# A change to a kernel

A Trainium2 kernel in raw Bass. Each change is traced through the code before it is run; then its result is given, and at the end why.

## The inputs

From the reference program:

~~~python
D_MODEL = 1024
BATCH = 1
SEQ = 512
DEPTH = 1
DEC_BATCH = 1
DEC_SEQ = 512
PAST_LEN = 128
MIX_WIDTH = D_MODEL
MLA_WIDTH = MIX_WIDTH // 2
POOL_WIDTH = MIX_WIDTH - MLA_WIDTH
N_HEADS = 8
QK_NOPE_DIM = 64
QK_ROPE_DIM = 32
QK_HEAD_DIM = QK_NOPE_DIM + QK_ROPE_DIM
V_HEAD_DIM = MLA_WIDTH // N_HEADS
Q_LORA_RANK = D_MODEL // 4
KV_LORA_RANK = D_MODEL // 8
ROPE_THETA = 10000.0
Q_BLOCK = 128
POOL_WINDOWS = (2, 4, 8, 16)
N_POOL_GROUPS = len(POOL_WINDOWS)
POOL_GROUP_DIM = POOL_WIDTH // N_POOL_GROUPS
IN_WIDTH = Q_LORA_RANK + KV_LORA_RANK + QK_ROPE_DIM + POOL_WIDTH
D_FF = 2816
CONV_WIDTH = 3
PLE_DIM = 256
EPS = 1e-6
kernel_name = 'hybrid_mla_pool_encoder'
_drawn_inputs = setup_inputs
def setup_inputs(seed: int = 0) -> dict:
    key = jax.random.key(seed)
    ks = jax.random.split(key, 24)
    f32 = jnp.float32
    def nrm(k, shape, fan_in):
        return jax.random.normal(k, shape, f32) * (fan_in ** -0.5)
    def gain(k, shape):
        return 1.0 + 0.05 * jax.random.normal(k, shape, f32)
    L = DEPTH
    return {
        'x_prompt': jax.random.normal(ks[0], (BATCH, SEQ, D_MODEL), f32),
        'x_sample': jax.random.normal(ks[1], (DEC_BATCH, DEC_SEQ, D_MODEL), f32),
        'p_prompt': jax.random.normal(ks[2], (DEPTH, BATCH, SEQ, PLE_DIM), f32),
        'p_sample': jax.random.normal(ks[3], (DEPTH, DEC_BATCH, DEC_SEQ, PLE_DIM), f32),
        'norm1': gain(ks[4], (L, D_MODEL)),
        'w_in': nrm(ks[5], (L, D_MODEL, IN_WIDTH), D_MODEL),
        'q_a_norm': gain(ks[6], (L, Q_LORA_RANK)),
        'w_q_b': nrm(ks[7], (L, Q_LORA_RANK, N_HEADS, QK_HEAD_DIM), Q_LORA_RANK),
        'kv_a_norm': gain(ks[8], (L, KV_LORA_RANK)),
        'w_kv_b': nrm(ks[9], (L, KV_LORA_RANK, N_HEADS, QK_NOPE_DIM + V_HEAD_DIM), KV_LORA_RANK),
        'pool_w': nrm(ks[10], (L, N_POOL_GROUPS, POOL_GROUP_DIM, POOL_GROUP_DIM), POOL_GROUP_DIM),
        'pool_scale': gain(ks[11], (L, POOL_WIDTH)),
        'w_out': nrm(ks[12], (L, MIX_WIDTH, D_MODEL), MIX_WIDTH),
        'norm2': gain(ks[13], (L, D_MODEL)),
        'w_up': nrm(ks[14], (L, D_MODEL, 2 * D_FF), D_MODEL),
        'conv_w': nrm(ks[15], (L, CONV_WIDTH, 2 * D_FF), CONV_WIDTH),
        'conv_b': 0.02 * jax.random.normal(ks[16], (L, 2 * D_FF), f32),
        'w_down': nrm(ks[17], (L, D_FF, D_MODEL), D_FF),
        'norm3': gain(ks[18], (L, D_MODEL)),
        'w_ple_gate': nrm(ks[19], (L, D_MODEL, D_MODEL), D_MODEL),
        'b_ple_gate': 0.02 * jax.random.normal(ks[20], (L, D_MODEL), f32),
        'w_ple_proj': nrm(ks[21], (L, PLE_DIM, D_MODEL), PLE_DIM),
        'final_norm': gain(ks[22], (D_MODEL,)),
    }
def setup_inputs(seed=0):
    import zlib
    import numpy as np
    out = dict(_drawn_inputs(seed))
    spreads = {}
    factors = {'q_a_norm': 8.0,
     'kv_a_norm': 8.0,
     'conv_b': 18.047,
     'norm3': 200.0,
     'b_ple_gate': 200.0,
     'pool_scale': 8.0,
     'norm2': 6.879,
     'p_prompt': 2.794,
     'p_sample': 2.796,
     'w_ple_gate': 3.976,
     'w_ple_proj': 2.785}
    for name, (base, spread) in spreads.items():
        noise = np.random.default_rng([zlib.crc32(name.encode()), seed]).standard_normal(out[name].shape)
        drawn = base * np.exp(spread * noise) if base else spread * noise
        out[name] = __import__('jax').numpy.asarray(drawn.astype(out[name].dtype))
    for name, factor in factors.items():
        out[name] = (out[name] * factor).astype(out[name].dtype)
    return out
~~~

## The kernel

This version passes the check below. Parts that the changes do not touch are left out, as marked.

~~~python
from contextlib import ExitStack
import numpy as np
import concourse.bass as bass
from concourse import mybir
F32 = mybir.dt.float32
F32R = mybir.dt.float32r
ACT = mybir.ActivationFunctionType
ALU = mybir.AluOpType
AX_X = mybir.AxisListType.X
P = 128
D = 1024
S = 512
NSEQ = 2
KT = D // P
TT = S // P
Q_RANK, KV_RANK, ROPE, NOPE, V_DIM, HEADS = 256, 128, 32, 64, 64, 8
HEAD = NOPE + ROPE
POOL_WINDOWS = (2, 4, 8, 16)
PAD = 8
UB = S + 2 * PAD
FF = 2816
FT = FF // P
NPAIR = FT // 2
EPS = 1e-6
N1 = 4 * 2 * FT
N2, N3, GQ = N1 + KT, N1 + 2 * KT, N1 + 3 * KT
GKV, PSC, BG = GQ + 2, GQ + 3, GQ + 7
# ... lines 28 to 34 stand in the diff
        def sb(name, shape, dt=F32):
            return ctx.enter_context(nc.sbuf_tensor(name, shape, dt))
        def sem(name):
            return ctx.enter_context(nc.semaphore(name))
        XT = sb("XT", [P, NSEQ * KT * S])
        XH = sb("XH", [P, NSEQ, KT, S], F32R)
        XL = sb("XL", [P, NSEQ, KT, S], F32R)
        xt = XT[:, :].rearrange("p (s k t) -> p s k t", s=NSEQ, k=KT)
        R = sb("R", [P, NSEQ, S])
        ident = sb("ident", [P, P])
        ones = sb("ones", [P, P])
        par = sb("par", [P, NPAR])
        WR = sb("WR", [P, 2, KT, P])
        WH = sb("WH", [P, 2, KT, P], F32R)
        WL = sb("WL", [P, 2, KT, P], F32R)
        diag = sb("diag", [P, TT, P])
        edge = sb("edge", [P, 4, 2 * PAD])
        V_COL, R_COL, SSX, NB, RS, RC, FS, FV, FR, HALF, CP = 0, 40, 80, 88, 92, 96, 100, 116, 124, 132, 140
        col = sb("col", [P, CP + 32])
        SF = sb("SF", [P, 5124])
        with ExitStack() as tail:
            TL = tail.enter_context(nc.sbuf_tensor("TL", [P, 4 * D], F32))
        GHL = sb("GHL", [P, 2, 2, NSEQ, S], F32R)
        WDHL = sb("WDHL", [P, 2, 2, D], F32R)
        CHL = sb("CHL", [P, 2, 3, NSEQ, S], F32R)
# ... lines 60 to 62 left out
        SQT = SF[:, 1028:1540]
# ... lines 64 to 73 left out
        QTMP = SQT
        QH, QL = GHL[:, 0], GHL[:, 1]
        KH = WDHL[:, 0].rearrange("p h (s t) -> p h s t", s=NSEQ)
# ... lines 77 to 86 stand in the diff
        PLH = WDHL[:, 0].rearrange("p k (a m) -> p a k m", m=P)
        PLL = WDHL[:, 1].rearrange("p k (a m) -> p a k m", m=P)
        PH, PL = CHL[:, 0], CHL[:, 1]
        gain_row = TL[:, 0:D]
# ... lines 91 to 96 stand in the diff
        win_in = [sem(f"win_in{i}") for i in range(2)]
# ... lines 98 to 104 stand in the diff
        w_hi, w_lo, rot_done = sem("w_hi"), sem("w_lo"), sem("rot_done")
        consts_set, par_tr, par_copied = sem("consts_set"), sem("par_tr"), sem("par_copied")
        x_tr, x_hi, x_split, x_sq = sem("x_tr"), sem("x_hi"), sem("x_split"), sem("x_sq")
        v_ready, col_ready, diag_ready, rb_ready = sem("v_ready"), sem("col_ready"), sem("diag_ready"), sem("rb_ready")
        r_copied, sq_ready, ss_ready = sem("r_copied"), sem("sq_ready"), sem("ss_ready")
        acc_ready, acc_free = sem("acc_ready"), sem("acc_free")
        kr_step, kr_ready, kr_hi, kr_done = sem("kr_step"), sem("kr_ready"), sem("kr_hi"), sem("kr_done")
# ... lines 112 to 117 left out
        k_hi, k_lo = sem("k_hi"), sem("k_lo")
        s_ready, max_ready, exp_done, rc_ready, p_norm = (sem(n) for n in (
            "s_ready", "max_ready", "exp_done", "rc_ready", "p_norm"))
        p_tr, pt_ready, o_ready, o_hi, o_lo = (sem(n) for n in ("p_tr", "pt_ready", "o_ready", "o_hi", "o_lo"))
        wo_ready, x2_ready, sq_mul, sq_sum = sem("wo_ready"), sem("x2_ready"), sem("sq_mul"), sem("sq_sum")
        sq_zero = sem("sq_zero")
        x2_hi, x2_lo = sem("x2_hi"), sem("x2_lo")
# ... lines 125 to 132 stand in the diff
            "gate_ready", "ple_ready", "gz_ready", "sig_ready", "gp_ready", "x4_ready"))
        f_tr, f_sq, f_sum, f_v, f_r, f_out = (sem(n) for n in ("f_tr", "f_sq", "f_sum", "f_v", "f_r", "f_out"))
        block = ctx.enter_context(nc.Block())
        def slot(n):
            return n % 2
        def f_bank(g):
            return ps[[2, 3, 6, 7, 2, 3, 6, 7, 2, 3, 6, 7, 0, 1, 4, 5][g]]
        def mm3(pe, out, wh, wl, xh, xl, first, last):
            pe.matmul(out, wh, xh, start=first, stop=False)
            pe.matmul(out, wh, xl, start=False, stop=False)
            return pe.matmul(out, wl, xh, start=False, stop=last)
        def split_w_hi(act, n, free, count, cols=KT, base=0):
# ... lines 145 to 147 left out
        def split_w_lo(dve, n, count, cols=KT, base=0):
            dve.wait_ge(w_hi, count + 1)
            dve.tensor_tensor(WL[:, slot(n), base:cols, :], WR[:, slot(n), base:cols, :],
                              WH[:, slot(n), base:cols, :].bitcast(F32), ALU.subtract).then_inc(w_lo, 1)
# ... lines 152 to 181 left out
        def wtile(v):
            return v.rearrange("(k p) m -> p k m", p=P)
        @block.sync
        def _(sp):
# ... lines 186 to 217 left out
            for s in range(NSEQ):
                if s == 0:
                    for n in range(T_OUT, T_OUT + 4):
                        sp.wait_ge(w_lo, n - 1)
                        sp.dma_start(WR[:, slot(n), :, :], wtile(w["w_out"][:, (n - T_OUT) * P:(n - T_OUT + 1) * P])).then_inc(ring_in[slot(n)], 16)
                    sp.wait_ge(o_lo, 2 * HEADS)
                    for q in range(4):
                        sp.dma_start(XT[:, q * 2048:(q + 1) * 2048], xt_dram[:, q * 2048:(q + 1) * 2048]).then_inc(xt_back[q], 16)
                with sp.Fori(0 if s else 2, KT // 2) as i:
                    for c in range(2):
# ... lines 228 to 281 stand in the diff
        @block.tensor
        def _(pe):
            def x_unit(u):
                s, f = divmod(u, KT)
# ... lines 286 to 302 left out
            def sums(bank, s):
                for t in range(TT):
                    ins = pe.matmul(ps[bank][:, s * TT + t:s * TT + t + 1], SQ[:, s, t * P:(t + 1) * P], ones[:, 0:1],
                                    start=True, stop=True)
                return ins
            def spread(q, bank):
                pe.wait_ge(diag_ready, q + 1)
                pe.matmul(ps[bank][:, :], ones[:, :], diag[:, :, :], start=True, stop=True).then_inc(rb_ready, 1)
# ... lines 311 to 475 left out
            def up(i, c, fresh=False, seqs=range(NSEQ)):
                n = T_UP + c
                pe.wait_ge(w_lo, i * 4 + (n + 1))
                for s in seqs:
                    if c >= 2:
                        pe.wait_ge(u_ready, i * 8 + 2 * (c - 2) + s + 1)
                    elif not fresh:
                        pe.wait_ge(u_ready, i * 8 + (2 * c + s - 3))
                    for k in range(KT):
                        if fresh and c == 0:
                            pe.wait_ge(x2_lo, s * KT + k + 1)
# ... lines 487 to 513 stand in the diff
                ins = sums(6, s)
            ins.then_inc(ss_ready, 1)
            up(0, 0, fresh=True, seqs=[1])
            spread(B_X2, 4)
# ... lines 518 to 564 stand in the diff
                    for h in range(2):
                        g = (s * TT + t) * 2 + h
                        if 4 <= g < 12:
                            pe.wait_ge(f_out, g - 3)
                        for f in range(4):
# ... lines 570 to 603 stand in the diff
        def _(act):
            small = [("norm1", 8), ("norm2", 8), ("norm3", 8), ("q_a_norm", 2), ("kv_a_norm", 1), ("pool_scale", 4),
                     ("b_ple_gate", 8)]
# ... lines 607 to 638 left out
            def copy_r(q, bank):
                act.wait_ge(rb_ready, q + 1)
                act.activation(R[:, q % 2, :], ps[bank][:, :], ACT.Copy).then_inc(r_copied, 1)
# ... lines 642 to 768 left out
            def ring_hi(n, more, free, count):
                act.wait_ge(ring_in[slot(n)], more * 8 + 16 * ((n - T_OUT) // 2 + 1))
                split_w_hi(act, n, free, count)
# ... lines 772 to 787 left out
            def convolve(i, c):
                f, val = divmod(c, 2)
                for s in range(NSEQ):
                    t, r = i * 8 + (2 * c + s), i * 4 + (2 * f + s)
                    act.wait_ge(u_ready, t + 1)
                    if val:
                        act.wait_ge(silu_done, r + 1)
                    elif f or not isinstance(i, int):
                        act.wait_ge(g_ready, r - 1)
                    tap, bias = (col[:, CP + 2 * (2 * q + val) + f:CP + 2 * (2 * q + val) + f + 1] for q in (1, 3))
                    act.activation(C[:, s, :], U[:, s, 1:S + 1], ACT.Identity, scale=tap, bias=bias).then_inc(tap1, 1)
                for s in range(NSEQ):
# ... lines 800 to 858 stand in the diff
                        g = 2 * t + h
                        act.wait_ge(f_tr, g + 1)
                        if g >= 2:
# ... lines 862 to 888 stand in the diff
            def f32(v):
                return v.bitcast(F32)
            dve.memset(ones[:, :], 1.0).then_inc(consts_set, 1)
            dve.memset(col[:, HALF:HALF + 8], -0.5).then_inc(consts_set, 1)
            dve.wait_ge(par_tr, 1)
            dve.tensor_copy(par[:, N1:NPAR], ps[7][:, 0:NPAR - N1]).then_inc(par_copied, 1)
# ... lines 895 to 910 left out
            def mean(out, total, n, done=None):
                dve.tensor_scalar(out, total, 1.0 / n, EPS, ALU.mult, ALU.add).then_inc(done, 1)
# ... lines 913 to 1116 left out
            def taps(i, c):
                f, val = divmod(c, 2)
                tap_l, tap_r = (col[:, CP + 2 * (2 * q + val) + f:CP + 2 * (2 * q + val) + f + 1] for q in (0, 2))
                for s in range(NSEQ):
                    t = i * 8 + (2 * c + s)
                    dve.wait_ge(tap1, t + 1)
                    dve.scalar_tensor_tensor(C[:, s, :], U[:, s, 0:S], tap_l, C[:, s, :], ALU.mult, ALU.add).then_inc(tap0, 1)
                for s in range(NSEQ):
                    t = i * 8 + (2 * c + s)
                    dve.wait_ge(tap0, t + 1)
                    dve.scalar_tensor_tensor(C[:, s, :], U[:, s, 2:S + 2], tap_r, C[:, s, :], ALU.mult, ALU.add).then_inc(conv_done, 1)
            def product(i, f):
                for s in range(NSEQ):
# ... lines 1130 to 1144 stand in the diff
                    for s in range(NSEQ):
                        if first and c == 0:
# ... lines 1147 to 1206 stand in the diff
                    dve.tensor_tensor(col[:, FV + t:FV + t + 1], col[:, FS + 2 * t:FS + 2 * t + 1],
                                      col[:, FS + 2 * t + 1:FS + 2 * t + 2], ALU.add).then_inc(f_sum, 1)
                    dve.wait_ge(f_sum, t + 1)
                    mean(col[:, FV + t:FV + t + 1], col[:, FV + t:FV + t + 1], D, f_v)
                stats(tiles[0])
                for t in tiles:
                    if t + 1 in tiles:
                        stats(t + 1)
                    dve.wait_ge(f_r, t + 1)
                    if t >= 3:
                        dve.wait_ge(out_done[t % 3], 16 * (t // 3))
                    for h in range(2):
                        cols = slice(h * S, (h + 1) * S)
                        dve.scalar_tensor_tensor(OT[:, t % 3, cols], f_bank(2 * t + h)[:, :],
# ... lines 1221 to 1251 stand in the diff
            def rot_columns(n, k):
                q = ROPE // 2
                pool.tensor_scalar(WR[:, slot(n), 0:k, HEAD:HEAD + q], WR[:, slot(n), 0:k, HEAD - q:HEAD], -1.0, 1.0,
                                   ALU.mult, ALU.mult).then_inc(rot_done, 1)
                pool.tensor_copy(WR[:, slot(n), 0:k, HEAD + q:P], WR[:, slot(n), 0:k, NOPE:NOPE + q]).then_inc(rot_done, 1)
            def root(q, n, count):
                pool.wait_ge(v_ready, count)
                pool.tensor_tensor(col[:, R_COL + 4 * q:R_COL + 4 * q + n], col[:, V_COL + 4 * q:V_COL + 4 * q + n],
                                   col[:, HALF:HALF + n], ALU.pow).then_inc(col_ready, 1)
# ... lines 1261 to 1316 left out
            with pool.Fori(1, NPAIR) as i:
                place_taps(i)
            pool.wait_ge(g_ready, 4 * NPAIR)
            pool.memset(SQ[:, :, :], 0.0).then_inc(sq_zero, 1)
            pool.wait_ge(sq_zero, 2)
            for k in range(NSEQ * KT):
                s = k // KT
                pool.wait_ge(x3_sq, k + 1)
                pool.tensor_tensor(SQ[:, s, :], SQ[:, s, :], sq3[k % 2], ALU.add).then_inc(sq_sum, 1)
                pool.wait_ge(sq_sum, 16 + k + 1)
            root(B_X3, 4, 5)
            root(B_X3 + 1, 4, 6)
            for t in range(NSEQ * TT):
                pool.wait_ge(f_v, t + 1)
                pool.tensor_tensor(col[:, FR + t:FR + t + 1], col[:, FV + t:FV + t + 1], col[:, HALF:HALF + 1],
                                   ALU.pow).then_inc(f_r, 1)
_WEIGHTS = ["norm1", "w_in", "q_a_norm", "w_q_b", "kv_a_norm", "w_kv_b", "pool_w", "pool_scale", "w_out", "norm2",
            "w_up", "conv_w", "conv_b", "w_down", "norm3", "w_ple_gate", "b_ple_gate", "w_ple_proj", "final_norm"]
def _constants():
    inv = 1.0 / (10000.0 ** (np.arange(0, ROPE, 2, dtype=np.float32) / ROPE))
    ang = np.arange(S, dtype=np.float32)[:, None] * inv[None, :]
    emb = np.concatenate([ang, ang], axis=-1).T
    cos, sin = np.cos(emb).astype(np.float32), np.sin(emb).astype(np.float32)
    scale = np.float32(HEAD ** -0.5)
# ... lines 1341 to 1356 left out
    p_in = [dram(n, np.asarray(inputs[n])[0, 0]) for n in ("p_prompt", "p_sample")]
# ... lines 1358 to 1363 left out
~~~

## The check

Each version is built for the chip and then run in the instruction-level simulator with its race detector on. The run must end, and the outputs must be finite and agree with the reference within bounds. A version can fail by a data race, a semaphore race, a deadlock, NaN or inf, wrong values, a read of memory that it has not written, or a refusal by the build. The simulator fills memory that was never written with NaN and refuses most reads of bytes that still belong to an earlier tile. The race detector takes semaphore waits and drains, with what follows from them, as order. Queue order serves between TensorE's matmuls and transposes, except in the row-tile case below; on another engine it does not order a compute instruction's write after an earlier compute instruction's read, whatever the distance. It also counts as data races, when nothing orders them, two engines on one PSUM bank and 32-partition quadrant, reads included; two matmuls from different row tiles of one tiling mode into one bank and quadrant; and two Pool instructions in which different Q7 cores both read or both write the same 16 partitions, the cores being counted from each operand's start partition. A wait on an engine's compute instruction covers its earlier compute instructions. Most reads of SBUF or PSUM bytes last written under another tensor's name are refused, padding included.

## Change 1, to the kernel above

~~~diff
--- before.py
+++ after.py
@@ -28,7 +28,8 @@
 NPAR = BG + KT
 T_IN, T_POOL, T_ATT, T_OUT = 0, 8, 9, 17
 T_UP = T_OUT + NSEQ * KT
-T_GATE = T_UP + 4 * NPAIR
+T_DN = T_UP + 4 * NPAIR
+T_GATE = T_DN + NSEQ * FT
 B_X, B_KV, B_Q, B_X2, B_X3 = 0, 2, 4, 6, 8
 def encoder(nc, x, p_in, w, y, consts):
     with ExitStack() as ctx:
@@ -77,10 +78,11 @@
         KL = WDHL[:, 1].rearrange("p h (s t) -> p h s t", s=NSEQ)
         U = SF[:, 0:1028].rearrange("p (s t) -> p s t", s=NSEQ)
         C = SF[:, 1028:2052].rearrange("p (s t) -> p s t", s=NSEQ)
-        SG = SF[:, 2052:3076].rearrange("p (s t) -> p s t", s=NSEQ)
-        WDR = SF[:, 3076:5124].rearrange("p (k m) -> p k m", k=2)
-        sq3 = [SQT, SF[:, 1540:2052]]
-        ptok = SF[:, 2052:3076].rearrange("p (t d) -> p t d", t=TT)
+        SG = SF[:, 2052:4100].rearrange("p (f s t) -> p f s t", f=2, s=NSEQ)
+        GR = SF[:, 4100:5124].rearrange("p (a t) -> p a t", a=2)
+        GH, GL = GHL[:, 0, :, 0, :], GHL[:, 1, :, 0, :]
+        sq3 = [SF[:, 2052:2564], SF[:, 2564:3076]]
+        ptok = TL[:, 0:2048].rearrange("p (s t d) -> p s t d", s=NSEQ, t=TT)
         PLR = SF[:, 3076:3588].rearrange("p (a k m) -> p a k m", a=2, k=2)
         GZ = SF[:, 3588:4612].rearrange("p (a t) -> p a t", a=2)
         GS = [SF[:, 4612:5124], SF[:, 1540:2052]]
@@ -91,6 +93,7 @@
         OT = TL[:, D:4 * D].rearrange("p (a d) -> p a d", a=3)
         ps = [ctx.enter_context(nc.psum_tensor(f"ps{b}", [P, 512], F32)) for b in range(8)]
         xt_dram = nc.dram_tensor("xt_scratch", (P, NSEQ * KT * S), F32, kind="Internal").ap()
+        g_dram = nc.dram_tensor("g_scratch", (P, FT * NSEQ * S), F32, kind="Internal").ap()
         ident_in, gains_in, taps_in, tabs_in, edge_in, row_in = (sem(n) for n in (
             "ident_in", "gains_in", "taps_in", "tabs_in", "edge_in", "row_in"))
         x_in = [sem(f"x_in{i}") for i in range(2 * TT)]
@@ -98,7 +101,9 @@
         ring_in = [sem(f"ring_in{i}") for i in range(2)]
         poolw_in, wq_in, wkv_in = sem("poolw_in"), sem("wq_in"), sem("wkv_in")
         ple_in = [sem(f"ple_in{i}") for i in range(2)]
-        wd_in, p_in_sem = sem("wd_in"), sem("p_tokens_in")
+        p_in_sem = sem("p_tokens_in")
+        g_out = [sem(f"g_out{i}") for i in range(2)]
+        g_in = [sem(f"g_in{i}") for i in range(2)]
         xt_spilled = [sem(f"xt_spilled{i}") for i in range(2)]
         xt_back = [sem(f"xt_back{i}") for i in range(4)]
         out_done = [sem(f"out_done{i}") for i in range(3)]
@@ -125,8 +130,7 @@
         up_ready, u_ready, tap1, tap0, conv_done, silu_done, g_ready = (sem(n) for n in (
             "up_ready", "u_ready", "tap1", "tap0", "conv_done", "silu_done", "g_ready"))
         cp_ready, u_pads = sem("cp_ready"), sem("u_pads")
-        g_hi, g_lo, wd_hi, wd_lo, dn_ready, dn_free = (sem(n) for n in (
-            "g_hi", "g_lo", "wd_hi", "wd_lo", "dn_ready", "dn_free"))
+        g_hi, g_lo, dn_tile, dn_ready, dn_free = (sem(n) for n in ("g_hi", "g_lo", "dn_tile", "dn_ready", "dn_free"))
         x3_hi, x3_lo, x3_sq, p_tr_ready, p_hi, p_lo = (sem(n) for n in ("x3_hi", "x3_lo", "x3_sq", "p_tr_ready", "p_hi", "p_lo"))
         pl_hi, pl_lo = sem("pl_hi"), sem("pl_lo")
         gate_ready, ple_ready, gz_ready, sig_ready, gp_ready, x4_ready = (sem(n) for n in (
@@ -228,54 +232,76 @@
                         n = T_OUT + s * KT + c
                         sp.wait_ge(w_lo, i * 2 + (n - 1))
                         sp.dma_start(WR[:, slot(n), :, :], wtile(w["w_out"][:, bass.ds(i * P * 2 + c * P, P)])).then_inc(ring_in[slot(n)], 16)
-            def load_pair(i, first=False):
-                for c in range(4):
-                    n = T_UP + c
-                    f = (c // 2) * P + (c % 2) * FF
-                    sp.wait_ge(w_lo, i * 4 + (n - 1))
-                    sp.dma_start(WR[:, slot(n), :, :], wtile(w["w_up"][:, bass.ds(i * 2 * P + f, P)])).then_inc(ring_in[slot(n)], 16)
-                    if c == 1:
-                        if not first:
-                            sp.wait_ge(wd_lo, i)
-                        sp.dma_start(WDR, w["w_down"][bass.ds(i * 2 * P, 2 * P), :].rearrange("(k p) m -> p k m", p=P)).then_inc(wd_in, 16)
-            load_pair(0, first=True)
+            sp.dma_start(ptok[:, 0], p_in[0].rearrange("(t p) d -> p t d", p=P)).then_inc(p_in_sem, 16)
+            sp.dma_start(ptok[:, 1], p_in[1].rearrange("(t p) d -> p t d", p=P)).then_inc(p_in_sem, 16)
+            def load_up(i, c):
+                n = T_UP + c
+                f = (c // 2) * P + (c % 2) * FF
+                sp.wait_ge(w_lo, i * 4 + (n - 1))
+                sp.dma_start(WR[:, slot(n), :, :], wtile(w["w_up"][:, bass.ds(i * 2 * P + f, P)])).then_inc(ring_in[slot(n)], 16)
+            def store_g(i, f):
+                sp.wait_ge(g_ready, i * 4 + (2 * f + 2))
+                sp.dma_start(g_dram[:, bass.ds(i * 4 * S + f * 2 * S, 2 * S)],
+                             SG[:, f].rearrange("p s t -> p (s t)")).then_inc(g_out[f], 16)
+            for c in range(4):
+                load_up(0, c)
             with sp.Fori(1, NPAIR) as i:
-                load_pair(i)
+                load_up(i, 0)
+                store_g(i - 1, 0)
+                load_up(i, 1)
+                load_up(i, 2)
+                store_g(i - 1, 1)
+                load_up(i, 3)
+            def load_down(s, k, c):
+                j = s * FT + c
+                sp.wait_ge(w_lo, k + (T_DN + j - 1))
+                sp.dma_start(WR[:, slot(j), :, :],
+                             w["w_down"][bass.ds(k * P + c * P, P), :].rearrange("p (a m) -> p a m", m=P)).then_inc(ring_in[slot(T_DN + j)], 16)
+            def load_g(s, k, c, first=False):
+                j = s * FT + c
+                if not first:
+                    sp.wait_ge(g_lo, k + (j - 1))
+                sp.dma_start(GR[:, slot(j), :], g_dram[:, bass.ds(k * 2 * S + (c * 2 * S + s * S), S)]).then_inc(g_in[slot(j)], 16)
+            load_down(0, 0, 0)
+            store_g(NPAIR - 1, 0)
+            load_down(0, 0, 1)
+            for c in range(2):
+                sp.wait_ge(g_out[c], 16)
+                load_g(0, 0, c, first=True)
+            load_down(0, 0, 2)
+            load_down(0, 0, 3)
+            store_g(NPAIR - 1, 1)
+            load_g(0, 0, 2)
+            load_g(0, 0, 3)
+            for c in range(2):
+                sp.wait_ge(g_out[c], 16 * NPAIR)
+            for s in range(NSEQ):
+                with sp.Fori(0 if s else 2, FT // 2) as q:
+                    for c in range(2):
+                        load_down(s, q * 2, c)
+                        load_g(s, q * 2, c)
             def store(s):
                 for t in range(TT):
                     g = s * TT + t
                     sp.wait_ge(f_out, 2 * (g + 1))
                     sp.dma_start(y[s][t * P:(t + 1) * P, :], OT[:, g % 3, :]).then_inc(out_done[g % 3], 16)
-            for s in range(NSEQ):
-                def gate_load(i, c):
-                    n = T_GATE + s * KT + c
-                    sp.wait_ge(w_lo, i * 2 + (n - 1))
-                    sp.dma_start(WR[:, slot(n), :, :], wtile(w["w_ple_gate"][:, bass.ds(i * P * 2 + c * P, P)])).then_inc(ring_in[slot(n)], 16)
-                def ple_load(i, c):
-                    sp.dma_start(PLR[:, c], wtile(w["w_ple_proj"][:, bass.ds(i * P * 2 + c * P, P)])).then_inc(ple_in[c], 16)
-                if s == 0:
-                    gate_load(0, 0)
-                    gate_load(0, 1)
-                    sp.wait_ge(wd_lo, NPAIR)
-                    ple_load(0, 0)
-                    ple_load(0, 1)
-                    sp.wait_ge(g_lo, 4 * NPAIR)
-                else:
-                    sp.wait_ge(p_tr_ready, 2)
-                sp.dma_start(ptok, p_in[s].rearrange("(t p) d -> p t d", p=P)).then_inc(p_in_sem, 16)
-                def both_loads(i):
-                    for c in range(2):
-                        gate_load(i, c)
-                        sp.wait_ge(pl_lo, i * 2 + (s * KT + c - 1))
-                        ple_load(i, c)
-                with sp.Fori(1 - s, KT // 2 - s) as i:
-                    both_loads(i)
-                if s == 0:
-                    sp.wait_ge(dn_ready, 16 * NPAIR)
+            def gate_load(k):
+                m, n = k % KT, T_GATE + k
+                sp.wait_ge(w_lo, n - 1)
+                sp.dma_start(WR[:, slot(n), :, :], wtile(w["w_ple_gate"][:, m * P:(m + 1) * P])).then_inc(ring_in[slot(n)], 16)
+            def ple_load(k):
+                m = k % KT
+                if k >= 2:
+                    sp.wait_ge(pl_lo, k - 1)
+                sp.dma_start(PLR[:, k % 2], wtile(w["w_ple_proj"][:, m * P:(m + 1) * P])).then_inc(ple_in[k % 2], 16)
+            for k in range(NSEQ * KT):
+                gate_load(k)
+                ple_load(k)
+                if k == KT:
+                    sp.wait_ge(dn_ready, 8 * NSEQ)
                     sp.dma_start(gain_row, w["final_norm"].partition_broadcast(P)).then_inc(row_in, 16)
-                else:
+                if k == NSEQ * KT - 3:
                     store(0)
-                    both_loads(KT // 2 - 1)
             store(1)
             for a in range(3):
                 sp.wait_ge(out_done[a], 16 * ((NSEQ * TT + 2 - a) // 3))
@@ -487,27 +513,25 @@
                         ins = mm3(pe, ps[2 * (c % 2) + s][:, :], WH[:, slot(n), k, :], WL[:, slot(n), k, :],
                                   XH[:, s, k, :], XL[:, s, k, :], k == 0, k == KT - 1)
                     ins.then_inc(up_ready, 1)
-            def down(i, s, last=False):
-                def half(m, k):
-                    ms = slice(m * P, (m + 1) * P)
-                    return mm3(pe, ps[4 + (s * KT + m) % 4][:, :], WDHL[:, 0, k, ms], WDHL[:, 1, k, ms],
-                               GHL[:, 0, k, s, :], GHL[:, 1, k, s, :], k == 0, k == 1)
-                begun = 0
-                if s == 0:
-                    pe.wait_ge(wd_lo, i + 1)
+            def turn_p(s):
+                pe.wait_ge(p_in_sem, 16 * (s + 1))
+                for k in range(2):
+                    for t in range(TT):
+                        ins = pe.transpose(ps[4 + 2 * s + k][:, t * P:(t + 1) * P], ptok[:, s, t, k * P:(k + 1) * P], ident[:, :])
+                    ins.then_inc(p_tr_ready, 1)
+            def down(s, q, c, first=False, last=False):
+                j = s * FT + c
+                pe.wait_ge(w_lo, q + (T_DN + j + 1))
+                pe.wait_ge(g_lo, q + (j + 1))
+                for m in range(KT):
+                    if first and s:
+                        pe.wait_ge(dn_free, m + 1)
+                    ins = mm3(pe, ps[m][:, :], WH[:, slot(j), m, :], WL[:, slot(j), m, :],
+                              GH[:, slot(j), :], GL[:, slot(j), :], first, last)
                     if last:
-                        pe.wait_ge(g_lo, i * 4 + 2)
-                        begun = 4
-                        for m in range(begun):
-                            half(m, 0)
-                    pe.wait_ge(g_lo, i * 4 + 4)
-                for m in range(KT):
-                    g = s * KT + m
-                    if g >= 4:
-                        pe.wait_ge(dn_free, i * 16 + g - 3)
-                    if m >= begun:
-                        half(m, 0)
-                    half(m, 1).then_inc(dn_ready, 1)
+                        ins.then_inc(dn_ready, 1)
+                if not last:
+                    ins.then_inc(dn_tile, 1)
             up(0, 0, fresh=True, seqs=[0])
             pe.wait_ge(sq_sum, 16)
             for s in range(NSEQ):
@@ -518,47 +542,46 @@
             up(0, 1, fresh=True, seqs=[0])
             spread(B_X2 + 1, 5)
             up(0, 1, fresh=True, seqs=[1])
+            pe.wait_ge(r_copied, 4)
+            turn_p(0)
+            turn_p(1)
             up(0, 2)
             up(0, 3)
-            with pe.Fori(0, NPAIR // 2) as j:
-                for i in (j * 2 + 1, j * 2 + 2):
-                    up(i, 0)
-                    up(i, 1)
-                    down(i - 1, 0)
-                    down(i - 1, 1)
-                    up(i, 2)
-                    up(i, 3)
-            def turn_p(s):
-                pe.wait_ge(p_in_sem, 16 * (s + 1))
-                for k in range(2):
-                    if s == 1:
-                        pe.wait_ge(p_lo, k + 1)
-                    for t in range(TT):
-                        ins = pe.transpose(ps[2 + k][:, t * P:(t + 1) * P], ptok[:, t, k * P:(k + 1) * P], ident[:, :])
-                    ins.then_inc(p_tr_ready, 1)
-            down(NPAIR - 1, 0, last=True)
+            with pe.Fori(1, NPAIR) as i:
+                for c in range(4):
+                    up(i, c)
             pe.wait_ge(u_ready, 8 * NPAIR)
-            turn_p(0)
-            down(NPAIR - 1, 1)
-            def gate(s, i, c):
-                n = T_GATE + s * KT + c
-                pe.wait_ge(w_lo, i * 2 + (n + 1))
-                if not isinstance(i, int) or i > 0 or s:
-                    pe.wait_ge(gz_ready, i * 2 + (s * KT + c - 1))
-                for k in range(KT):
-                    if s == 0 and isinstance(i, int) and i == 0 and c == 0:
-                        pe.wait_ge(x3_lo, k + 1)
-                    ins = mm3(pe, ps[c][:, :], WH[:, slot(n), k, :], WL[:, slot(n), k, :],
-                              XH[:, s, k, :], XL[:, s, k, :], k == 0, k == KT - 1)
+            pe.wait_ge(p_lo, 4)
+            for s in range(NSEQ):
+                down(s, 0, 0, first=True)
+                down(s, 0, 1)
+                with pe.Fori(1, FT // 2 - 1) as q:
+                    down(s, q * 2, 0)
+                    down(s, q * 2, 1)
+                down(s, 0, FT - 2)
+                down(s, 0, FT - 1, last=True)
+            def gate(k):
+                s, m = divmod(k, KT)
+                n, c = T_GATE + k, k % 2
+                pe.wait_ge(w_lo, n + 1)
+                if k >= 2:
+                    pe.wait_ge(gz_ready, k - 1)
+                else:
+                    pe.wait_ge(dn_free, KT + c + 1)
+                for a in range(KT):
+                    if m == 0:
+                        pe.wait_ge(x3_lo, s * KT + a + 1)
+                    ins = mm3(pe, ps[c][:, :], WH[:, slot(n), a, :], WL[:, slot(n), a, :],
+                              XH[:, s, a, :], XL[:, s, a, :], a == 0, a == KT - 1)
                 ins.then_inc(gate_ready, 1)
-                pe.wait_ge(pl_lo, i * 2 + (s * KT + c + 1))
-                if isinstance(i, int) and i == 0 and c == 0:
-                    pe.wait_ge(p_lo, 2 * s + 2)
-                if not isinstance(i, int) or i > 0 or s:
-                    pe.wait_ge(gp_ready, i * 2 + (s * KT + c - 1))
-                for k in range(2):
-                    ins = mm3(pe, ps[4 + c][:, :], PLH[:, c, k, :], PLL[:, c, k, :],
-                              PH[:, k, s, :], PL[:, k, s, :], k == 0, k == 1)
+                pe.wait_ge(pl_lo, k + 1)
+                if k >= 2:
+                    pe.wait_ge(gp_ready, k - 1)
+                else:
+                    pe.wait_ge(dn_free, KT + 4 + c + 1)
+                for a in range(2):
+                    ins = mm3(pe, ps[4 + c][:, :], PLH[:, c, a, :], PLL[:, c, a, :],
+                              PH[:, a, s, :], PL[:, a, s, :], a == 0, a == 1)
                 ins.then_inc(ple_ready, 1)
             def turn_x4(s, tiles=range(TT)):
                 for t in tiles:
@@ -570,34 +593,29 @@
                             ins = pe.transpose(f_bank(g)[:, f * P:(f + 1) * P],
                                                xt[:, s, 4 * h + f, t * P:(t + 1) * P], ident[:, :])
                         ins.then_inc(f_tr, 1)
-            for s in range(NSEQ):
-                if s == 0:
-                    pe.wait_ge(dn_free, 16 * NPAIR)
-                    pe.wait_ge(sq_sum, 16 + KT)
-                    sums(6, 0).then_inc(ss_ready, 1)
-                else:
-                    pe.wait_ge(x3_lo, 2 * KT)
-                    turn_p(1)
-                gate(s, 0, 0)
-                if s == 0:
-                    spread(B_X3, 7)
-                    pe.wait_ge(v_ready, 5)
-                    pe.wait_ge(sq_sum, 16 + 2 * KT)
-                    sums(6, 1).then_inc(ss_ready, 1)
-                gate(s, 0, 1)
-                if s == 0:
-                    pe.wait_ge(r_copied, 5)
-                    spread(B_X3 + 1, 7)
-                if s == 1:
-                    pe.wait_ge(r_copied, 6)
-                    pe.wait_ge(x4_ready, KT)
-                    turn_x4(0, [0, 1])
-                    gate(1, 1, 0)
-                    gate(1, 1, 1)
-                    turn_x4(0, [2, 3])
-                with pe.Fori(1 + s, KT // 2) as i:
-                    gate(s, i, 0)
-                    gate(s, i, 1)
+            pe.wait_ge(dn_free, KT + 3)
+            pe.wait_ge(sq_sum, 16 + KT)
+            sums(2, 0).then_inc(ss_ready, 1)
+            gate(0)
+            pe.wait_ge(dn_free, 2 * KT)
+            spread(B_X3, 3)
+            for k in range(1, KT):
+                gate(k)
+            pe.wait_ge(v_ready, 5)
+            pe.wait_ge(sq_sum, 16 + 2 * KT)
+            sums(2, 1).then_inc(ss_ready, 1)
+            gate(KT)
+            pe.wait_ge(r_copied, 5)
+            spread(B_X3 + 1, 3)
+            gate(KT + 1)
+            pe.wait_ge(r_copied, 6)
+            pe.wait_ge(x4_ready, KT)
+            turn_x4(0, [0, 1])
+            gate(KT + 2)
+            gate(KT + 3)
+            turn_x4(0, [2, 3])
+            for k in range(KT + 4, 2 * KT):
+                gate(k)
             pe.wait_ge(x4_ready, 2 * KT)
             turn_x4(1)
         @block.scalar
@@ -800,59 +818,71 @@
                     t, r = i * 8 + (2 * c + s), i * 4 + (2 * f + s)
                     if not val:
                         act.wait_ge(conv_done, t + 1)
-                        if f or not isinstance(i, int):
-                            act.wait_ge(g_lo, r - 1)
-                        act.activation(SG[:, s, :], C[:, s, :], ACT.Silu).then_inc(silu_done, 1)
-            def g_split(i, f):
-                for s in range(NSEQ):
-                    act.wait_ge(g_ready, i * 4 + (2 * f + s + 1))
-                    act.activation(GHL[:, 0, f, s, :], SG[:, s, :], ACT.Copy).then_inc(g_hi, 1)
+                        if s == 0 and not isinstance(i, int):
+                            act.wait_ge(g_out[f], i * 16)
+                        act.activation(SG[:, f, s, :], C[:, s, :], ACT.Silu).then_inc(silu_done, 1)
             def mlp(i):
                 act.wait_ge(cp_ready, i + 1)
                 convolve(i, 0)
                 ring_hi(T_UP + 2, i * 4, up_ready, i * 8 + 2)
                 convolve(i, 1)
                 ring_hi(T_UP + 3, i * 4, up_ready, i * 8 + 4)
-                act.wait_ge(dn_ready, i * 16)
-                g_split(i, 0)
-                act.wait_ge(wd_in, i * 16 + 16)
-                act.activation(WDHL[:, 0, :, :], WDR, ACT.Copy).then_inc(wd_hi, 1)
                 convolve(i, 2)
                 ring_hi(T_UP + 4, i * 4, up_ready, i * 8 + 6)
                 convolve(i, 3)
                 ring_hi(T_UP + 5, i * 4, up_ready, i * 8 + 8)
-                g_split(i, 1)
             mlp(0)
+            for s in range(NSEQ):
+                for k in range(2):
+                    act.wait_ge(p_tr_ready, 2 * s + k + 1)
+                    act.activation(PH[:, k, s, :], ps[4 + 2 * s + k][:, :], ACT.Copy).then_inc(p_hi, 1)
             with act.Fori(1, NPAIR) as i:
                 mlp(i)
-            def p_split(s):
-                for k in range(2):
-                    act.wait_ge(p_tr_ready, 2 * s + k + 1)
-                    act.activation(PH[:, k, s, :], ps[2 + k][:, :], ACT.Copy).then_inc(p_hi, 1)
-            for s in range(NSEQ):
-                for m in range(KT):
-                    act.wait_ge(dn_free, 16 * (NPAIR - 1) + s * KT + m + 1)
-                    act.activation(XH[:, s, m, :], xt[:, s, m, :], ACT.Copy,
-                                   scale=par[:, N3 + m:N3 + m + 1]).then_inc(x3_hi, 1)
-                    if s * KT + m >= 2:
-                        act.wait_ge(sq_sum, 16 + s * KT + m - 1)
-                    act.activation(sq3[m % 2], xt[:, s, m, :], ACT.Square).then_inc(x3_sq, 1)
-                if s == 0:
-                    p_split(0)
-            def ple_hi(i, c, free, count):
-                act.wait_ge(ple_in[c], i * 16 + 16)
+            def g_split(q, j):
+                act.wait_ge(g_in[slot(j)], q * 8 + 16 * (j // 2 + 1))
+                act.activation(GH[:, slot(j), :], GR[:, slot(j), :], ACT.Copy).then_inc(g_hi, 1)
+            def x3_hi_of(k):
+                s, m = divmod(k, KT)
+                act.wait_ge(dn_free, k + 1)
+                act.activation(XH[:, s, m, :], xt[:, s, m, :], ACT.Copy,
+                               scale=par[:, N3 + m:N3 + m + 1]).then_inc(x3_hi, 1)
+                if k >= 2:
+                    act.wait_ge(sq_sum, 16 + k - 1)
+                act.activation(sq3[m % 2], xt[:, s, m, :], ACT.Square).then_inc(x3_sq, 1)
+            def down(s, q, k):
+                j = s * FT + k
+                ring_hi(T_DN + j + 2, q, dn_tile, q + (s * (FT - 1) + k + 1))
+                g_split(q, j + 2)
+            g_split(0, 0)
+            g_split(0, 1)
+            with act.Fori(0, FT // 2 - 1) as q:
+                down(0, q * 2, 0)
+                down(0, q * 2, 1)
+            down(0, 0, FT - 2)
+            ring_hi(T_DN + FT + 1, 0, dn_ready, KT)
+            g_split(0, FT + 1)
+            for k in range(KT):
+                down(1, 0, k)
+                x3_hi_of(k)
+            with act.Fori(KT // 2, FT // 2 - 1) as q:
+                down(1, q * 2, 0)
+                down(1, q * 2, 1)
+            ring_hi(T_GATE, 0, dn_tile, 2 * (FT - 1))
+            ring_hi(T_GATE + 1, 0, dn_ready, 2 * KT)
+            def ple_hi(k, free, count):
+                act.wait_ge(ple_in[k % 2], 16 * (k // 2 + 1))
                 act.wait_ge(free, count)
-                act.activation(PLH[:, c], PLR[:, c], ACT.Copy).then_inc(pl_hi, 1)
-            def gate(s, i, c, more=True):
-                k = s * KT + c
-                if more:
-                    ring_hi(T_GATE + k + 2, i * 2, gate_ready, i * 2 + (k + 1))
-                act.wait_ge(gz_ready, i * 2 + (k + 1))
-                if s or not isinstance(i, int):
-                    act.wait_ge(x4_ready, i * 2 + (k - 1))
-                act.activation(GS[c], GZ[:, c, :], ACT.Sigmoid, bias=par[:, bass.ds(i * 2 + (BG + c), 1)]).then_inc(sig_ready, 1)
-                if more:
-                    ple_hi(i + (s * KT // 2 + 1), c, ple_ready, i * 2 + (k + 1))
+                act.activation(PLH[:, k % 2], PLR[:, k % 2], ACT.Copy).then_inc(pl_hi, 1)
+            def gate(k):
+                m = k % KT
+                if k + 2 < 2 * KT:
+                    ring_hi(T_GATE + k + 2, 0, gate_ready, k + 1)
+                act.wait_ge(gz_ready, k + 1)
+                if k >= 2:
+                    act.wait_ge(x4_ready, k - 1)
+                act.activation(GS[k % 2], GZ[:, k % 2, :], ACT.Sigmoid, bias=par[:, BG + m:BG + m + 1]).then_inc(sig_ready, 1)
+                if k + 2 < 2 * KT:
+                    ple_hi(k + 2, ple_ready, k + 1)
             def finish(tiles):
                 for t in tiles:
                     for h in range(2):
@@ -862,27 +892,21 @@
                             act.wait_ge(f_sq, g - 1)
                         act.activation(SQ[:, h, :], f_bank(g)[:, :], ACT.Square,
                                        accum_out=col[:, FS + g:FS + g + 1]).then_inc(f_sq, 1)
-            for c in range(2):
-                ple_hi(0, c, dn_ready, 16 * NPAIR)
-            for s in range(NSEQ):
-                if s == 1:
-                    p_split(1)
-                if s == 0:
-                    copy_r(B_X3, 7)
-                gate(s, 0, 0)
-                gate(s, 0, 1)
-                if s == 0:
-                    copy_r(B_X3 + 1, 7)
-                if s == 1:
-                    finish([0, 1])
-                    gate(1, 1, 0)
-                    gate(1, 1, 1)
-                    finish([2, 3])
-                with act.Fori(1 + s, KT // 2 - s) as i:
-                    gate(s, i, 0)
-                    gate(s, i, 1)
-            for c in range(2):
-                gate(1, KT // 2 - 1, c, more=False)
+            for k in range(2):
+                ple_hi(k, dn_ready, 2 * KT)
+            copy_r(B_X3, 3)
+            for k in range(KT):
+                x3_hi_of(KT + k)
+                gate(k)
+            copy_r(B_X3 + 1, 3)
+            gate(KT)
+            gate(KT + 1)
+            finish([0, 1])
+            gate(KT + 2)
+            gate(KT + 3)
+            finish([2, 3])
+            for k in range(KT + 4, 2 * KT):
+                gate(k)
             finish(range(TT, 2 * TT))
         @block.vector
         def _(dve):
@@ -1130,15 +1154,7 @@
                     r = i * 4 + (2 * f + s)
                     dve.wait_ge(silu_done, r + 1)
                     dve.wait_ge(conv_done, i * 8 + (2 * (2 * f + 1) + s + 1))
-                    dve.tensor_tensor(SG[:, s, :], SG[:, s, :], C[:, s, :], ALU.mult).then_inc(g_ready, 1)
-            def g_lows(i, f):
-                for s in range(NSEQ):
-                    dve.wait_ge(g_hi, i * 4 + (2 * f + s + 1))
-                    dve.tensor_tensor(GHL[:, 1, f, s, :], SG[:, s, :], f32(GHL[:, 0, f, s, :]), ALU.subtract).then_inc(g_lo, 1)
-            def add_down(i, s, m):
-                g = s * KT + m
-                dve.wait_ge(dn_ready, i * 16 + (g + 1))
-                dve.tensor_tensor(xt[:, s, m, :], xt[:, s, m, :], ps[4 + g % 4][:, :], ALU.add).then_inc(dn_free, 1)
+                    dve.tensor_tensor(SG[:, f, s, :], SG[:, f, s, :], C[:, s, :], ALU.mult).then_inc(g_ready, 1)
             def mlp(i, first):
                 for c in range(4):
                     f, val = divmod(c, 2)
@@ -1147,60 +1163,74 @@
                             dve.wait_ge(r_copied, s + 3)
                         scaled(i, c, s)
                     taps(i, c)
-                    if c == 1 and not first:
-                        add_down(i - 1, 0, 0)
-                        add_down(i - 1, 0, 1)
                     if val:
                         product(i, f)
                     split_w_lo(dve, T_UP + c + 2, i * 4 + (T_UP + c + 2))
-                    if c == 1:
-                        if not first:
-                            for g in range(2, NSEQ * KT):
-                                add_down(i - 1, g // KT, g % KT)
-                        g_lows(i, 0)
-                        dve.wait_ge(wd_hi, i + 1)
-                        dve.tensor_tensor(WDHL[:, 1, :, :], WDR, f32(WDHL[:, 0, :, :]), ALU.subtract).then_inc(wd_lo, 1)
-                    if c == 3:
-                        g_lows(i, 1)
             dve.wait_ge(u_pads, 1)
             mlp(0, True)
+            for s in range(NSEQ):
+                for k in range(2):
+                    dve.wait_ge(p_hi, 2 * s + k + 1)
+                    dve.tensor_tensor(PL[:, k, s, :], ps[4 + 2 * s + k][:, :], f32(PH[:, k, s, :]), ALU.subtract).then_inc(p_lo, 1)
             with dve.Fori(1, NPAIR) as i:
                 mlp(i, False)
-            def p_lows(s):
-                for k in range(2):
-                    dve.wait_ge(p_hi, 2 * s + k + 1)
-                    dve.tensor_tensor(PL[:, k, s, :], ps[2 + k][:, :], f32(PH[:, k, s, :]), ALU.subtract).then_inc(p_lo, 1)
+            def g_low(q, j):
+                dve.wait_ge(g_hi, q + (j + 1))
+                dve.tensor_tensor(GL[:, slot(j), :], GR[:, slot(j), :], f32(GH[:, slot(j), :]), ALU.subtract).then_inc(g_lo, 1)
+            def down_lows(q, j):
+                split_w_lo(dve, T_DN + j, q + (T_DN + j))
+                g_low(q, j)
+            def add_down(k):
+                s, m = divmod(k, KT)
+                dve.wait_ge(dn_ready, k + 1)
+                dve.tensor_tensor(xt[:, s, m, :], xt[:, s, m, :], ps[m][:, :], ALU.add).then_inc(dn_free, 1)
             def x3_low(k):
                 s, m = divmod(k, KT)
                 dve.wait_ge(x3_hi, k + 1)
                 dve.scalar_tensor_tensor(XL[:, s, m, :], xt[:, s, m, :], par[:, N3 + m:N3 + m + 1], f32(XH[:, s, m, :]),
                                          ALU.mult, ALU.subtract).then_inc(x3_lo, 1)
-            for k in range(2 * KT):
-                add_down(NPAIR - 1, k // KT, k % KT)
-                if k:
-                    x3_low(k - 1)
-                if k == KT:
-                    p_lows(0)
-            x3_low(2 * KT - 1)
-            def ple_low(i, c):
-                dve.wait_ge(pl_hi, i * 2 + (c + 1))
-                dve.tensor_tensor(PLL[:, c], PLR[:, c], f32(PLH[:, c]), ALU.subtract).then_inc(pl_lo, 1)
-            def gate(s, i, c, more=True):
-                k = s * KT + c
-                m = i * 2 + c
-                dve.wait_ge(gate_ready, i * 2 + (k + 1))
-                if s or not isinstance(i, int):
-                    dve.wait_ge(sig_ready, i * 2 + (k - 1))
+            g_low(0, 0)
+            g_low(0, 1)
+            with dve.Fori(1, FT // 2) as q:
+                down_lows(q * 2, 0)
+                down_lows(q * 2, 1)
+            add_down(0)
+            add_down(1)
+            down_lows(0, FT)
+            for m in range(2, KT):
+                add_down(m)
+            down_lows(0, FT + 1)
+            for k in range(KT):
+                down_lows(0, FT + k + 2)
+                x3_low(k)
+            with dve.Fori(KT // 2 + 1, FT // 2) as q:
+                down_lows(q * 2, FT)
+                down_lows(q * 2, FT + 1)
+            split_w_lo(dve, T_GATE, T_GATE)
+            for m in range(2):
+                add_down(KT + m)
+            split_w_lo(dve, T_GATE + 1, T_GATE + 1)
+            for m in range(2, KT):
+                add_down(KT + m)
+            def ple_low(k):
+                dve.wait_ge(pl_hi, k + 1)
+                dve.tensor_tensor(PLL[:, k % 2], PLR[:, k % 2], f32(PLH[:, k % 2]), ALU.subtract).then_inc(pl_lo, 1)
+            def gate(k):
+                s, m = divmod(k, KT)
+                c = k % 2
+                dve.wait_ge(gate_ready, k + 1)
+                if k >= 2:
+                    dve.wait_ge(sig_ready, k - 1)
                 dve.tensor_tensor(GZ[:, c, :], ps[c][:, :], R[:, s, :], ALU.mult).then_inc(gz_ready, 1)
-                if more:
-                    split_w_lo(dve, T_GATE + k + 2, i * 2 + (T_GATE + k + 2))
-                dve.wait_ge(ple_ready, i * 2 + (k + 1))
-                dve.wait_ge(sig_ready, i * 2 + (k + 1))
+                if k + 2 < 2 * KT:
+                    split_w_lo(dve, T_GATE + k + 2, T_GATE + k + 2)
+                dve.wait_ge(ple_ready, k + 1)
+                dve.wait_ge(sig_ready, k + 1)
                 dve.tensor_tensor(GS[c], ps[4 + c][:, :], GS[c], ALU.mult).then_inc(gp_ready, 1)
-                dve.wait_ge(gp_ready, i * 2 + (k + 1))
-                dve.tensor_tensor(xt[:, s, bass.ds(m, 1), :], xt[:, s, bass.ds(m, 1), :], GS[c], ALU.add).then_inc(x4_ready, 1)
-                if more:
-                    ple_low(i + (s * KT // 2 + 1), c)
+                dve.wait_ge(gp_ready, k + 1)
+                dve.tensor_tensor(xt[:, s, m, :], xt[:, s, m, :], GS[c], ALU.add).then_inc(x4_ready, 1)
+                if k + 2 < 2 * KT:
+                    ple_low(k + 2)
             def finish(tiles):
                 def stats(t):
                     dve.wait_ge(f_sq, 2 * t + 2)
@@ -1221,31 +1251,26 @@
                                                  col[:, FR + t:FR + t + 1], gain_row[:, cols], ALU.mult, ALU.mult).then_inc(f_out, 1)
             def norm3(s):
                 dve.wait_ge(ss_ready, 4 + s)
-                mean(col[:, V_COL + 32 + 4 * s:V_COL + 36 + 4 * s], ps[6][:, 4 * s:4 * s + 4], D, v_ready)
+                mean(col[:, V_COL + 32 + 4 * s:V_COL + 36 + 4 * s], ps[2][:, 4 * s:4 * s + 4], D, v_ready)
                 diagonal(B_X3 + s, 5 + s)
-            for c in range(2):
-                ple_low(0, c)
-            for s in range(NSEQ):
-                if s == 1:
-                    p_lows(1)
-                if s == 0:
-                    norm3(0)
-                dve.wait_ge(r_copied, 5 + s)
-                gate(s, 0, 0)
-                if s == 0:
-                    norm3(1)
-                gate(s, 0, 1)
-                if s == 1:
-                    dve.wait_ge(row_in, 16)
-                    finish([0, 1])
-                    gate(1, 1, 0)
-                    gate(1, 1, 1)
-                    finish([2, 3])
-                with dve.Fori(1 + s, KT // 2 - s) as i:
-                    gate(s, i, 0)
-                    gate(s, i, 1)
-            for c in range(2):
-                gate(1, KT // 2 - 1, c, more=False)
+            for k in range(2):
+                ple_low(k)
+            norm3(0)
+            dve.wait_ge(r_copied, 5)
+            for k in range(KT):
+                x3_low(KT + k)
+                gate(k)
+            norm3(1)
+            dve.wait_ge(r_copied, 6)
+            gate(KT)
+            gate(KT + 1)
+            dve.wait_ge(row_in, 16)
+            finish([0, 1])
+            gate(KT + 2)
+            gate(KT + 3)
+            finish([2, 3])
+            for k in range(KT + 4, 2 * KT):
+                gate(k)
             finish(range(TT, 2 * TT))
         @block.gpsimd
         def _(pool):
~~~

### Trace

1. Hunks in order.
 - Constants: `T_DN = T_UP + 4 * NPAIR`, and T_GATE moves up by 44.
 - Views: SG becomes two-deep, GR appears, GH/GL are carved from GHL, sq3 moves, ptok moves into TL.
 - DRAM g_scratch; semaphores g_out, g_in, dn_tile.
 - sync: ptok loads, store_g, load_down, load_g, flat gate/ple loads.
 - tensor: turn_p moves to ps[4..7], down over ps[0..7], gates flattened, x3 sums on ps[2], spreads on ps[3].
 - scalar and vector: matching splits, and x3 of sequence 1 folded into the gate loop. The Pool block has no hunk.

2. Constants by hand. T_OUT = 17, T_UP = 17 + 16 = 33, T_DN = 33 + 44 = 77, T_GATE = 77 + 44 = 121. T_DN is odd, so slot(T_DN + j) is the opposite of slot(j).

3. ptok in TL. TL is 4096 fp32, and GHL holds 2·2·2·512 = 4096 fp32, allocated after TL's stack closes. ptok appears to share bytes with GHL[:,0], formerly QH. The sync queue earlier executed `sp.wait_ge(o_lo, 2 * HEADS)`, so all heads' outputs precede the load. Other users in the omitted lines cannot be seen. GH later overwrites those bytes; ScalarE does that after `act.wait_ge(p_tr_ready, 2 * s + k + 1)` has reached 4. gain_row waits for dn_ready 16, the last read of GH. These orders hold.

4. turn_p banks. ps[4] and ps[5] carried the x2 spreads, ps[6] the sums. `pe.wait_ge(r_copied, 4)` covers both copies. The mean read of bank 6 came earlier on that chain, through v_ready and the diagonals. PH and PL are drained before the first down by `pe.wait_ge(p_lo, 4)`. Closed.

5. g_out as a shared semaphore: can several stores meet one wait? At pair i, `act.wait_ge(g_out[f], i * 16)` precedes the Silu that leads to g_ready and so to store_g(i, f). Store i is therefore issued only after i stores have landed, one in flight per semaphore. At `sp.wait_ge(g_out[c], 16)`, store 0 is already known complete. The final `16 * NPAIR` = 176 is exact.

6. g_in and GR. load_g for j waits g_lo ≥ j−1, so tile j−2 in that GR slot has been split. g_split(0,0) waits g_in[0] ≥ 16, g_split(0,2) waits 32, one load in flight per slot. GR, GH, GL and the PE all use slot(j). Consistent.

7. WR for the down tiles: do all engines name one slot? The load reads `sp.dma_start(WR[:, slot(j), :, :],` with `.then_inc(ring_in[slot(T_DN + j)], 16)`. For j = 0 it writes WR[:,0] and increments ring_in[1]. The DVE side is `split_w_lo(dve, T_DN + j, ...)`, and the printed body uses `WR[:, slot(n), base:cols, :]` and `WL[:, slot(n), ...]` with n = 77, so slot 1. The PE reads `WH[:, slot(j), m, :]`, slot 0. Load and multiply use one parity, the split uses the other.

8. Follow the ordering at the first such load. The last up tile is load_up(10, 3): n = 36, actual tile 33 + 3 + 40 = 76, in slot 0. It waits w_lo ≥ 75 and then fills WR[:,0]. The next weight load is load_down(0, 0, 0): it waits w_lo ≥ 77 − 1 = 76, writes WR[:,0]. Since tile n's lower split brings w_lo to n + 1, the value 76 means tile 75 (slot 1) has been split. It says nothing of tile 76.

9. When is tile 76 consumed? In mlp(10) on DVE, c = 1 calls split_w_lo with T_UP + 3 + 40 = 76, which reads WR[:,0] and takes w_lo from 76 to 77. That is after w_lo = 76, the very value that releases the load. store_g(9, 1), the item between them on the sync queue, waits only g_ready 40, all of pair 9. So the DMA for tile 77 may write WR[:,0] while tile 76's own DMA is landing or while its split reads it. The Trainium skill's DMA page states that two DMAs, even through the same engine and queue, are not ordered without a completion semaphore, so queue position does not help. This is an unordered write against a write and a read, on every schedule. Were the correct slot 1 addressed, w_lo ≥ 76 would have covered it.

10. Middle and last trips. load_down j = 1 waits w_lo 77 and writes WR[:,1]; tile 77's split, at w_lo 77→78, reads WR[:,1]. The same conflict recurs through j = 43. If no race were reported, the PE would still multiply WH of the wrong parity: for j = 0, WH[:,0] is tile 76's or 78's slot.

11. SF overlays. sq3 lies in SG[f=0] at 2052:3076 and PLR in SG[f=1]. Both are used after the sync queue's 176 waits, which ScalarE meets through later g_in loads. GZ and GS overlap GR only after all down matmuls. Ordered.

12. Down banks. For s = 1, `pe.wait_ge(dn_free, m + 1)` precedes each first matmul. add_down reads ps[m] after dn_ready. Each group is alone in its bank, and its first matmul has start set. For the gates, ps[0], ps[1], ps[4], ps[5] wait dn_free 9, 10, 13, 14. Bank 2 waits 11, bank 3 waits 16. Closed.

13. x3 statistics against the unchanged Pool. Pool runs `for k in range(NSEQ * KT):` over all 16 x3_sq before `root(B_X3, 4, 5)`. ScalarE has given only 8 when it reaches `copy_r(B_X3, 3)`, which waits rb_ready 9. The spread needs diag_ready 9. diagonal's body is left out; its arguments (B_X3 + s, 5 + s) fit a wait on root's col_ready. Then Pool waits for x3_sq 9, which sits behind copy_r in `x3_hi_of(KT + k)`. That would be a cycle, met only after the whole down phase.

14. Final part. f_bank's g = 0..3 use banks 2, 3, 6, 7, after r_copied 6 and dn_free 16; g = 12..15 use 0, 1, 4, 5 after x4_ready 16. No fault appears there.

15. Weighing. Two faults stand: the slot parity of load_down, and the probable x3 cycle later. The former comes first, at the boundary from up tiles to down tiles: WR[:,0] is rewritten with only tile 75 known split. It rests on printed lines and holds on any schedule. Wrong values and the hang would come behind it. The forecast is a data race on WR.

Verdict before the run: it fails with a data race (chance of passing: 3 in 100).

### Result

The version failed with a data race.

~~~text
RaceCondition: Single-core race (core 0)
WRITE(WR) without proper synchronization with prior op WRITE(WR) that updates ring_in0 to 480, but this WRITE only waited on ring_in0 >= 464. Both are SDMA packets (numbered per (queue, engine) ring, over the whole run, in the order their producers registered them): prior is packets on HWDGE queue of SP (qSPDynamicHW) engines 0,1,2,3,4,5,6,7,8,9,10,11,12,13,14,15 (#120 on engine 0); current is packets on HWDGE queue of SP (qSPDynamicHW) engines 0,1,2,3,4,5,6,7,8,9,10,11,12,13,14,15 (#121 on engine 0): same ring (engine 0), but no packet from #120 up to (not including) #121 carries DMB or WB, a [cut]
Prior Instruction I-252 :  SP DMACopy out=[dt.float32@WR_set:[[2048, 128], [128, 8], [1, 128]], R64[SP_bcreg0_lo:SP_bcreg0_hi]] in=[dt.float32@in_w_up_set:R[SP_tmp_250][[5632, 128], [720896, 8], [1, 128]], R64[SP_bcreg0_lo:SP_bcreg0_hi]] queue=qSPDynamicHW mode=Copy oob_is_err=True cce_op=AluOpType.bypass single_packet=False ant_dge_precooked=True  update:S[ring_in0]+=16
Current Instruction I-256 :  SP DMACopy wait:S[w_lo]>=76 out=[dt.float32@WR_set:[[2048, 128], [1, 1024]]] in=[dt.float32@in_w_down_set:[[1024, 128], [1, 1024]]] queue=qSPDynamicHW mode=Copy oob_is_err=True cce_op=AluOpType.bypass single_packet=False ant_dge_precooked=True  update:S[ring_in1]+=16
~~~

## Trying a fix

Steps 7 to 9 found it: I-256, tile 77, waits w_lo 76 yet writes I-252's slot 0, unfinished until ring_in0 480. Load and multiply need `slot(T_DN + j)`. Also mended: step 13's likely cycle; and the wait on `p_in_sem` now counts both loads.

~~~diff
--- before.py
+++ after.py
@@ -256,5 +256,5 @@
                 j = s * FT + c
                 sp.wait_ge(w_lo, k + (T_DN + j - 1))
-                sp.dma_start(WR[:, slot(j), :, :],
+                sp.dma_start(WR[:, slot(T_DN + j), :, :],
                              w["w_down"][bass.ds(k * P + c * P, P), :].rearrange("p (a m) -> p a m", m=P)).then_inc(ring_in[slot(T_DN + j)], 16)
             def load_g(s, k, c, first=False):
@@ -515,5 +515,5 @@
                     ins.then_inc(up_ready, 1)
             def turn_p(s):
-                pe.wait_ge(p_in_sem, 16 * (s + 1))
+                pe.wait_ge(p_in_sem, 16 * NSEQ)
                 for k in range(2):
                     for t in range(TT):
@@ -527,5 +527,5 @@
                     if first and s:
                         pe.wait_ge(dn_free, m + 1)
-                    ins = mm3(pe, ps[m][:, :], WH[:, slot(j), m, :], WL[:, slot(j), m, :],
+                    ins = mm3(pe, ps[m][:, :], WH[:, slot(T_DN + j), m, :], WL[:, slot(T_DN + j), m, :],
                               GH[:, slot(j), :], GL[:, slot(j), :], first, last)
                     if last:
@@ -1350,5 +1350,6 @@
                 pool.tensor_tensor(SQ[:, s, :], SQ[:, s, :], sq3[k % 2], ALU.add).then_inc(sq_sum, 1)
                 pool.wait_ge(sq_sum, 16 + k + 1)
-            root(B_X3, 4, 5)
+                if k == KT - 1:
+                    root(B_X3, 4, 5)
             root(B_X3 + 1, 4, 6)
             for t in range(NSEQ * TT):
~~~

Tile 77 now writes slot 1, which w_lo 76 frees, and the multiply reads the slot that the splits fill. Pool takes the first root after eight squares, when v_ready 5 needs only sq_sum 24, so ScalarE can reach square nine. The token wait of 32 counts both loads, which are issued together. The ring counts agree. The left-out body of `diagonal` and the reuse of old buffers remain as risks, so a pass is likely but not sure. Chance of passing: 77 in 100.

The patched version passed the check.

The patched version passes, so the load's `slot(T_DN + j)` cures the reported race, and the multiply's reads the slot that the splits fill, w_down keeping the shared ring. The Pool hunk rests on `diagonal`, left out, as the try's "likely" says; no run showed the cycle or tested that hunk or the token wait alone. The DMA page's rule on shared semaphores supports that wait. The patched version was not run on a chip.

## Why change 1 failed

A wait frees one buffer slot, and the load, split and multiply of a tile must all name that slot. This follows from the two-slot ring in the code. Before the change, w_down had its own buffer, `WDR`, and the w_up loads took slot and semaphore from one `slot(n)`.

A chip could meet this race: by the DMA page, when a later descriptor on one engine and queue completes, an earlier one need not have finished writing. Whatever the timing, the split reads a slot that its own load did not fill, so it splits another tile's weights (not run).

The trace in hindsight. Steps 7 and 8 decided it, and 9 drew the race from them.

One step is false in a detail. Step 9 calls `store_g(9, 1)` "the item between them on the sync queue". The loop issues `store_g(i - 1, 1)` before `load_up(i, 3)`, so nothing stands between tile 76's load and `load_down(0, 0, 0)`. The finding does not need it.

The cycle in step 13 was rated probable, diagonal's body being left out. The failing run stopped before it. The patched version does not have it: `root(B_X3, 4, 5)` now runs inside Pool's loop at `k == KT - 1`.

Step 5 asked of g_out whether several transfers can meet one wait, but no step asked it of p_in_sem, where two token loads are issued back to back and `turn_p(0)` waited for 16. The failing run's message does not name that semaphore. Step 3 rested partly on left-out lines about the users of TL's bytes; the later pass reported nothing there.

To carry over. When tiles from a new loop join an existing ring of slots, compute the slot number used by the load, its semaphore, the split and the matmul for the first tile, and check that the wait frees that very slot.
